# A change to a kernel

A Trainium2 kernel in raw Bass. Each change is traced through the code before it is run; then its result is given, and at the end why.

## The inputs

From the reference program:

~~~python
D_MODEL = 1024
BATCH = 1
SEQ = 512
DEPTH = 2
DEC_BATCH = 1
DEC_SEQ = 64
PAST_LEN = 128
CHUNK = 64
LEFT_CHUNKS = 8
BAND_PAST = LEFT_CHUNKS * CHUNK
BAND = BAND_PAST + CHUNK
N_HEADS = 16
HEAD_DIM = D_MODEL // N_HEADS
REL_CLIP = 128
N_REL = 2 * REL_CLIP + 1
CONV_WIDTH = 31
CONV_STATE = CONV_WIDTH - 1
N_GROUPS = 4
EXPERTS_PER_GROUP = 8
N_EXPERTS = N_GROUPS * EXPERTS_PER_GROUP
TOP_K_IN_GROUP = 2
D_EXPERT = D_MODEL // 4
N_MIXERS = 2
N_ATTN_LAYERS = (DEPTH + 1) // 2
N_CONV_LAYERS = DEPTH // 2
RMS_EPS = 1e-6
LN_EPS = 1e-5
KV_KEEP = min(BAND_PAST, PAST_LEN)
kernel_name = 'streaming_chunkattn_conformerconv_hmoe'
_drawn_inputs = setup_inputs
def setup_inputs(seed: int = 0) -> dict:
    key = jax.random.key(seed)
    ks = jax.random.split(key, 26)
    f32 = jnp.float32
    D = D_MODEL
    A, C, L = N_ATTN_LAYERS, N_CONV_LAYERS, DEPTH
    def nrm(k, shape, scale):
        return jax.random.normal(k, shape, f32) * scale
    return {
        'x_prompt': nrm(ks[0], (BATCH, SEQ, D), 1.0),
        'x_sample': nrm(ks[1], (DEC_BATCH, DEC_SEQ, D), 1.0),
        'cache_attn_k': nrm(ks[2], (A, DEC_BATCH, KV_KEEP, N_HEADS, HEAD_DIM), 1.0),
        'cache_attn_v': nrm(ks[3], (A, DEC_BATCH, KV_KEEP, N_HEADS, HEAD_DIM), 1.0),
        'cache_conv': nrm(ks[4], (C, DEC_BATCH, CONV_STATE, D), 0.5),
        'norm_mix': 1.0 + nrm(ks[5], (L, D), 0.05),
        'norm_ffn': 1.0 + nrm(ks[6], (L, D), 0.05),
        'norm_final': 1.0 + nrm(ks[7], (D,), 0.05),
        'w_qkv': nrm(ks[8], (A, D, 3 * D), D ** -0.5),
        'w_o': nrm(ks[9], (A, D, D), D ** -0.5),
        'rel_table': nrm(ks[10], (A, N_HEADS, N_REL), 0.5),
        'w_pw1': nrm(ks[11], (C, D, 2 * D), D ** -0.5),
        'b_pw1': nrm(ks[12], (C, 2 * D), 0.02),
        'w_dw': nrm(ks[13], (C, CONV_WIDTH, D), CONV_WIDTH ** -0.5),
        'b_dw': nrm(ks[14], (C, D), 0.02),
        'ln_g': 1.0 + nrm(ks[15], (C, D), 0.05),
        'ln_b': nrm(ks[16], (C, D), 0.02),
        'w_pw2': nrm(ks[17], (C, D, D), D ** -0.5),
        'b_pw2': nrm(ks[18], (C, D), 0.02),
        'w_group': nrm(ks[19], (L, D, N_GROUPS), D ** -0.5),
        'b_group': nrm(ks[20], (L, N_GROUPS), 0.01),
        'w_router': nrm(ks[21], (L, D, N_EXPERTS), D ** -0.5),
        'b_router': nrm(ks[22], (L, N_EXPERTS), 0.01),
        'w_gate': nrm(ks[23], (L, N_EXPERTS, D, D_EXPERT), D ** -0.5),
        'w_up': nrm(ks[24], (L, N_EXPERTS, D, D_EXPERT), D ** -0.5),
        'w_down': nrm(ks[25], (L, N_EXPERTS, D_EXPERT, D), D_EXPERT ** -0.5),
    }
def setup_inputs(seed=0):
    import zlib
    import numpy as np
    out = dict(_drawn_inputs(seed))
    spreads = {}
    factors = {'ln_b': 2.939}
    for name, (base, spread) in spreads.items():
        noise = np.random.default_rng([zlib.crc32(name.encode()), seed]).standard_normal(out[name].shape)
        drawn = base * np.exp(spread * noise) if base else spread * noise
        out[name] = __import__('jax').numpy.asarray(drawn.astype(out[name].dtype))
    for name, factor in factors.items():
        out[name] = (out[name] * factor).astype(out[name].dtype)
    return out
~~~

## The kernel

This version passes the check below. Parts that the changes do not touch are left out, as marked.

~~~python
from contextlib import ExitStack
import concourse.bass as bass
from concourse import mybir
F32 = mybir.dt.float32
I32 = mybir.dt.int32
ALU = mybir.AluOpType
ACT = mybir.ActivationFunctionType
AX = mybir.AxisListType
P = 128
ROWS64 = 64
BIG = 3.0e38
class Steps:
    def __init__(self, engine, sem):
        self.engine, self.sem, self.base, self.count = engine, sem, 0, 0
# ... lines 15 to 28 left out
def encoder(nc, x_prompt, x_sample, cache_attn_k, cache_attn_v, cache_conv,
# ... lines 30 to 34 left out
    DEC = x_sample.shape[1]
    TOKENS = SEQ + DEC
    TILES = SEQ // P + 1
    rows = [P] * (TILES - 1) + [DEC]
    C = D // P
# ... lines 40 to 45 left out
    GROUPS = w_group.shape[2]
    EXPERTS = w_router.shape[2]
    PER_GROUP = EXPERTS // GROUPS
# ... lines 49 to 57 left out
    RC = GROUPS + EXPERTS
# ... lines 59 to 67 left out
    with ExitStack() as ctx:
# ... lines 69 to 72 left out
        psum = ctx.enter_context(nc.psum_tensor("bank", [P, 8, 512], F32))
        bank = [psum[:, i, :] for i in range(8)]
# ... lines 75 to 90 left out
        router_w = sb("router_w", [P, C, RC])
        router_b = sb("router_b", [P, RC])
        logits = sb("logits", [P, TILES, RC])
# ... lines 94 to 98 left out
        pen = sb("pen", [P, GROUPS])
        held = sb("held", [P, 2, EXPERTS])
        hot = sb("hot", [P, 2, TILES, EXPERTS])
        picked = sb("picked", [P, TILES, EXPERTS])
        before = sb("before", [P, TILES, EXPERTS])
        tok = sb("tok", [P, 11, TILES])
        gexp = sb("gexp", [P, TILES, GROUPS])
        down_iota = sb("down_iota", [P, EXPERTS])
# ... lines 107 to 166 left out
        part = cut(ring[:, 0, :], [W3, W3] + [TOKENS + DEC, KCOLS, (TILES + 1) * P] * 2 + [2 * SEQ])
# ... lines 168 to 172 left out
        part = cut(ring[:, 1, :], [C * D, HEADS * WIN])
# ... lines 174 to 177 left out
        part = cut(work[:], [PROBS * 2 * SEQ, 2 * 2 * P, 2 * P, EXT + 1])
# ... lines 179 to 186 left out
        part = cut(work[:], [D, D, D, D, FE, FE, FE, D])
# ... lines 188 to 193 left out
        part = cut(work[:], [2 * C * P, 2 * C * P, SPAN, SPAN, TOKENS])
# ... lines 195 to 205 left out
        part = cut(rest, [C * NV, C * STATE, NV, NV, C * 2 * STATE] + [OUTS] * 4)
# ... lines 207 to 227 left out
        dve_steps = sem("dve_steps"); act_steps = sem("act_steps"); pool_steps = sem("pool_steps")
# ... lines 229 to 235 left out
        proj_mm = sem("proj_mm"); proj_ev = sem("proj_ev")
        route_mm = sem("route_mm"); gates_max = sem("gates_max"); gates_exp = sem("gates_exp"); picks = sem("picks"); ranks = sem("ranks"); summed = sem("summed")
        routed = sem("routed"); ranked = sem("ranked"); placed = sem("placed"); far_routed = sem("far_routed")
        far_first = sem("far_first"); far_scattered = sem("far_scattered"); further_known = sem("further_known"); b2_in = sem("b2_in")
        tabbed = sem("tabbed"); tabled = sem("tabled"); x_out = sem("x_out"); gathered = [sem(f"gathered{j}") for j in range(TILES)]
# ... lines 241 to 264 left out
        def norm_act(act, steps, n, j):
            r = rows[j]
# ... lines 267 to 271 left out
        def norm_dve(dve, steps, n, j):
            r = rows[j]
            dve.wait_ge(rooted, TILES * n + j + 1)
            steps.done(nc.vector.reciprocal(ss[0:r, 2, j:j + 1], ss[0:r, 1, j:j + 1]))
            if j == 0:
                dve.wait_ge(gain_in, 16 * (n + 1))
            wait_x(dve, n, j)
            out = (xf if n % 2 else xn)[0:r, j, :]
            nc.vector.scalar_tensor_tensor(out, x[0:r, j, :], ss[0:r, 2, j:j + 1], gain[0:r, 0, :], ALU.mult,
                                           ALU.mult).then_inc(normed, 1)
        TURN_BANKS = ((0, 1), (2, 7))
        def turn_pe(pe, n, j):
            r, at = rows[j], TILES * n + j
            pe.wait_ge(normed, at + 1)
            if at >= 2:
                pe.wait_ge(turn_ev_a, at - 1)
                pe.wait_ge(turn_ev_d, at - 1)
            src = xf_pc if n % 2 else xn_pc
            for c in range(C):
                b = bank[TURN_BANKS[at % 2][c // 4]]
                mm = nc.tensor.transpose(b[:, (c % 4) * P:(c % 4) * P + r], src[0:r, j, c, :],
                                         ident[0:r, 0:r])
            mm.then_inc(turned, 1)
        def turn_copy(eng, copy, n, j, half, done):
            r, at = rows[j], TILES * n + j
            if n == 1 and j == 0:
                for s in range(2):
                    eng.wait_ge(kv_out[s], 64 * PAIRS // 2 + 16)
            eng.wait_ge(turned, at + 1)
            src = bank[TURN_BANKS[at % 2][half]][:].rearrange("p (c t) -> p c t", c=4)
            dst = xw if n % 2 else xt
            copy(dst[:, 4 * half:4 * half + 4, j * P:j * P + r], src[:, :, 0:r]).then_inc(done, 1)
        def turn_act(act, n, j):
            turn_copy(act, nc.scalar.copy, n, j, 0, turn_ev_a)
        def turn_dve(dve, n, j):
            turn_copy(dve, nc.vector.tensor_copy, n, j, 1, turn_ev_d)
        def norms_pe(pe, n):
            for j in range(TILES):
                turn_pe(pe, n, j)
        def norms_act(act, steps, n):
            for j in range(TILES + 1):
                if j >= 1 and n % 2:
                    turn_act(act, n, j - 1)
                if j < TILES:
                    norm_act(act, steps, n, j)
                if j >= 1 and n % 2 == 0 and n < 2 * LAYERS:
                    turn_act(act, n, j - 1)
        def norms_dve(dve, steps, n):
            for j in range(TILES + 2):
                if n > 0 and j < TILES:
                    combine_dve(dve, steps, n // 2 - 1, j)
                if 1 <= j <= TILES:
                    norm_dve(dve, steps, n, j - 1)
                if j >= 2 and n < 2 * LAYERS:
                    turn_dve(dve, n, j - 2)
        def wait_x(eng, n, j):
            if n == 0:
                eng.wait_ge(x_in[j], 16)
            elif n % 2:
                eng.wait_ge(proj_ev, 2 * TILES * (n // 2) + 2 * (j + 1))
            else:
                eng.wait_ge(combined, TILES * (n // 2 - 1) + j + 1)
        def broadcast(row):
            return bass.AP(row.tensor, row.offset, [[0, P], [1, row.shape[-1]]])
        def xt_tile(c, j):
            return xt[:, c, j * P:j * P + rows[j]]
        def project_pe(pe, l, act_t, w, ready):
            LAST = TILES - 1
            def half(j, h, between):
                at = 2 * TILES * l + 2 * j + h
                if 2 * j + h >= 2:
                    pe.wait_ge(proj_ev, at - 1)
                for c in range(C):
                    if c == C // 2:
                        between()
                    if ready is not None and j == h == 0:
                        pe.wait_ge(ready, c + 1)
                    mm = nc.tensor.matmul(bank[3 + h][0:rows[j], :], act_t[:, c, j * P:j * P + rows[j]],
                                          w[:, c, h * HALF:(h + 1) * HALF], start=c == 0, stop=c == C - 1)
                mm.then_inc(proj_mm, 1)
# ... lines 352 to 357 stand in the diff
                        if c == C - 1:
                            mm.then_inc(proj_mm, 1)
            for j in range(LAST):
# ... lines 361 to 379 stand in the diff
        def project_dve(dve, steps, l, bias_row):
            LAST = TILES - 1
            def add(j, h):
                dve.wait_ge(proj_mm, 2 * TILES * l + 2 * j + h + 1)
                r, cols = rows[j], slice(h * HALF, (h + 1) * HALF)
# ... lines 385 to 419 stand in the diff
        def step(t):
            i = t - 1
            if i < 0:
                return None, DEC, KEEP + DEC, SEQ, SEQ
            return i, P, (i + 1) * P, i * P, 0
        SC_LEAD = 1
        PT_LEAD = 3
        HT = TOKENS // 2
        def attn_pe(pe):
            def project(n, s, k, piece):
                def chunk(b, w, h):
                    for c in range(C):
                        mm = nc.tensor.matmul(bank[b][:, 0:HT], wa[s][:, w, c, :], xt[:, c, h * HT:(h + 1) * HT],
                                              start=c == 0, stop=c == C - 1)
                    return mm
                if piece == "q0":
                    pe.wait_ge(wa_in[s], 64 * (k + 1))
                    pe.wait_ge(v_ev, n)
                    chunk(0, 0, 0).then_inc(q_mm, 1)
                if piece == "q1":
                    pe.wait_ge(v4_ev, n)
                    chunk(1, 0, 1).then_inc(q_mm, 1)
                if piece == "k0":
                    pe.wait_ge(q_ev, 2 * n + 1)
                    chunk(0, 1, 0).then_inc(k_mm, 1)
                if piece == "k1":
                    pe.wait_ge(q_ev, 2 * n + 2)
                    chunk(1, 1, 1).then_inc(k_mm, 1)
                if piece == "kc":
                    pe.wait_ge(os_ev, n)
                    pe.wait_ge(krow_ev, n)
                    nc.tensor.transpose(bank[2][:, P:2 * P], kcache[:, s, :], ident[:, :]).then_inc(small_mm, 1)
                if piece in ("v0", "v1"):
                    part = int(piece[1])
                    if part == 0:
                        pe.wait_ge(k_ev, 2 * n + 1)
                    for j in (2 * part, 2 * part + 1):
                        for c in range(C):
                            mm = nc.tensor.matmul(bank[0][:, j * P:(j + 1) * P], xt_tile(c, j), wa[s][:, 2, c, :],
                                                  start=c == 0, stop=c == C - 1)
                    if part == 1:
                        mm.then_inc(v_mm, 1)
                if piece == "v4":
                    pe.wait_ge(k_ev, 2 * n + 2)
                    for c in range(C // 2):
                        for e in range(2):
                            mm = nc.tensor.matmul(bank[1][e * DEC:(e + 1) * DEC, 0:P], xt_tile(2 * c + e, TILES - 1),
                                                  wa[s][:, 2, 2 * c + e, :], start=c == 0, stop=c == C // 2 - 1)
                            if c == C // 2 - 1:
                                mm.then_inc(v4_mm, 1)
            def scores(n, s, t):
                i, q, nk, q0, k0 = step(t)
                g = n * STEPS + t
                if t == 0:
                    pe.wait_ge(q_ev, 2 * n + 2)
                    pe.wait_ge(k_ev, 2 * n + 2)
                    pe.wait_ge(small_ev, n + 1)
                pe.wait_ge(score_free, g + SC_LEAD)
                for h in range(2):
                    hd = slice(h * HD, (h + 1) * HD)
                    mm = nc.tensor.matmul(bank[3 + h][:, 0:nk], qt[s][hd, q0:q0 + P], kt[s][hd, k0:k0 + nk],
                                          start=True, stop=True)
                mm.then_inc(score_mm, 1)
            def turn(n, t):
                i, q, nk, q0, k0 = step(t)
                g = n * STEPS + t
                pe.wait_ge(probs, g + 1)
                pe.wait_ge(pt_ev, g + PT_LEAD)
                for h in range(2):
                    for j in range((nk + P - 1) // P):
                        m = min(P, nk - j * P)
                        if i is None and h == j == 0:
                            nc.tensor.matmul(bank[5][:, 0:q], prob[0:q, t % PROBS, h, 0:P], ident[0:q, 0:q],
                                             start=True, stop=True)
                            continue
                        mm = nc.tensor.transpose(bank[5 + h][0:m, j * q:(j + 1) * q],
                                                 prob[0:q, t % PROBS, h, j * P:j * P + m], ident[0:q, 0:q])
                mm.then_inc(pt_mm, 1)
            def values(n, s, k, t):
                i, q, nk, q0, k0 = step(t)
# ... lines 500 to 575 left out
            for j in range(TILES):
                turn_pe(pe, 0, j)
# ... lines 578 to 649 left out
        def attn_dve(dve, steps):
# ... lines 651 to 664 left out
            def add_bias(n, t):
# ... lines 666 to 676 left out
                else:
                    near = min(nk, WIN)
                    far = nk - near
                    if far:
                        V.tensor_tensor(prob[0:q, b, :, 0:far], psum[0:q, 3:5, 0:far],
                                        here(0, 1).to_broadcast([q, 2, far]), ALU.add)
# ... lines 683 to 685 left out
                V.tensor_reduce(soft[0:q, b, 0, :], prob[0:q, b, :, 0:nk], AX.X, ALU.max, negate=True).then_inc(maxed, 1)
            def normalise(n, t):
# ... lines 688 to 691 left out
                for h in range(2):
                    ins = V.tensor_scalar(prob[0:q, b, h, 0:nk], prob[0:q, b, h, 0:nk], soft[0:q, b, 2, h:h + 1], None,
                                          ALU.mult)
# ... lines 695 to 707 left out
                    if t == 1:
                        sample_copy(n)
                    if t + 2 < STEPS:
                        add_bias(n, t + 2)
                    if more and t in (1, 2):
                        key_copy(n + 1, s2, t - 1)
                if more:
                    value_copy(n + 1, s2, k2)
                    value4_copy(n + 1, s2, k2)
                prompt_copy(n)
            dve.sem_inc(score_free, SC_LEAD)
            for begins_free in (op_ev, *(x for m in (base, *extras) for x in (m.xt_ev_d, m.y_ev_d, m.hid))):
                dve.sem_inc(begins_free, FREE)
            value_copy(0, 0, 0, 3)
            value4_copy(0, 0, 0, 4)
            for h in range(2):
                key_copy(0, 0, h)
            dve.wait_ge(bias_masked, 1)
            PER = 2 * STEPS + 2
            with dve.Fori(0, PAIRS // 2 - 1) as it:
                steps.enter(it, PER)
                for s in range(2):
                    pair(2 * it + s, s, it, True)
            steps.leave(PAIRS // 2 - 1, PER)
            for s in range(2):
                pair(PAIRS - 2 + s, s, PAIRS // 2 - 1, s == 0)
        def cols(n):
            return dyn(n * P, P)
        def heads2d(a):
            return a.rearrange("t h d -> t (h d)")
        def attn_sync(sp):
            wq = w_qkv[0].rearrange("(p c) n -> p c n", c=C)
            def load(n, s):
                for w in range(3):
                    sp.dma_start(wa[s][:, w, :, :], wq[:, :, dyn(w * D + n * P, P)]).then_inc(wa_in[s], 16)
                sp.dma_start(kcache[:, s, :], heads2d(cache_attn_k[0, 0])[:, cols(n)]).then_inc(wa_in[s], 16)
            def load_v(n, s):
                sp.dma_start(vv[s][:, TILES, :], heads2d(cache_attn_v[0, 0])[:, cols(n)]).then_inc(vc_in[s], 16)
            sp.dma_start(wa[0][:, 2, :, :], wq[:, :, 2 * D:2 * D + P]).then_inc(wv_in, 16)
            for w in range(2):
                sp.dma_start(wa[0][:, w, :, :], wq[:, :, w * D:w * D + P]).then_inc(wa_in[0], 16)
            sp.wait_ge(rel_ext, 1)
            sp.dma_start(bias_rows.rearrange("(i c) h m -> (c h) i m", c=COPIES),
                         rel_sb[:, 0:EXT].unsqueeze(1).to_broadcast([P, P // COPIES, EXT])).then_inc(bias_in, 16)
            sp.dma_start(kcache[:, 0, :], heads2d(cache_attn_k[0, 0])[:, 0:P]).then_inc(wa_in[0], 16)
            load_v(0, 0)
            sp.wait_ge(bias_in, 16)
            sp.dma_start(bias, bass.AP(bias_rows.tensor, P - 1, [[HEADS * EXT - 1, P], [EXT, HEADS], [1, WIN]])).then_inc(bias_in, 16)
            load(1, 1)
            load_v(1, 1)
            sp.dma_start(wo_sb, w_o[0].rearrange("(c p) n -> p c n", p=P)).then_inc(wo_in, 16)
            with sp.Fori(0, PAIRS // 2 - 1) as it:
                for s in range(2):
                    n = 2 * it + s
                    sp.wait_ge(v4_mm, 2 * (n + 1))
                    sp.wait_ge(small_mm, n + 1)
                    load(n + 2, s)
                    sp.wait_ge(os_mm, n + 1)
                    load_v(n + 2, s)
        def attn_pool(pool):
            def store(n, s):
                pool.wait_ge(krow_ev, n + 1)
                pool.wait_ge(v_ev, n + 1)
                pool.wait_ge(v4_ev, n + 1)
                for src, dst in ((k_rows[:, s, 0, :], kp_out[0, 0]), (vv[s][:, TILES - 2, :], vp_out[0, 0])):
                    pool.dma_start(heads2d(dst)[:, cols(n)], src).then_inc(kv_out[s], 16)
                for src, dst in ((k_rows[0:DEC, s, 1, :], ks_out[0, 0]), (vv[s][0:DEC, TILES - 1, :], vs_out[0, 0])):
                    pool.dma_start(heads2d(dst)[KEEP - DEC:KEEP, cols(n)], src).then_inc(kv_out[s], 16)
            pool.wait_ge(bias_in, 32)
            pool.memset(bias[0:CHUNK, :, WIN - CHUNK:WIN], -BIG).then_inc(bias_masked, 1)
            zeros = lambda a: gain[:, 1, :].unsqueeze(1).to_broadcast([P, a, D])
            pool.dma_start(x_over.rearrange("(a p) d -> p a d", p=P), zeros(OPAIRS)).then_inc(zeros_in, 16)
            y_rows = y_sorted.rearrange("(a p) d -> p a d", p=P)
            few = SLOTS // P // PAIRS
            rest_rows = slice(PAIRS * few, SLOTS // P)
            for s in range(2):
                pool.dma_start(y_rows[:, rest_rows, s * HALF:(s + 1) * HALF],
                               zeros(SLOTS // P - PAIRS * few)[:, :, 0:HALF]).then_inc(base.y_out[s], 16)
            with pool.Fori(0, PAIRS // 2) as it:
                for s in range(2):
# ... lines 788 to 801 stand in the diff
                    pe.wait_ge(tabled, TILES * l + j - 1)
            for c in range(C):
                mm = nc.tensor.matmul(logits_at(j), xw[:, c, j * P:j * P + rows[j]], router_w[:, c, :],
                                      start=c == 0, stop=c == C - 1)
            mm.then_inc(route_mm, 1)
        def ranks_pe(pe, l, j):
            out = bank[6][:, j * EXPERTS:(j + 1) * EXPERTS]
            last = j == TILES - 1
            pe.wait_ge(picks, TILES * l + j + 1)
            if j >= 1:
                pe.wait_ge(summed, (TILES - 1) * l + j)
                pe.wait_ge(placed, TILES * l + j)
                nc.tensor.matmul(out, ones[:], before[:, j, :], start=True, stop=False)
            nc.tensor.matmul(out, lower[:], picked[:, j, :], start=j == 0, stop=True).then_inc(ranked, 1)
            if last:
                nc.tensor.matmul(bank[7][:, 0:EXPERTS], ones[:], before[:, j, :], start=True, stop=False)
                nc.tensor.matmul(bank[7][:, 0:EXPERTS], ones[:], picked[:, j, :], start=False, stop=True).then_inc(ranks, 1)
        def table_pe(pe, l, j):
            r, out = rows[j], bank[5][:, RC:RC + EPAIRS]
            pe.wait_ge(routed, TILES * l + j + 1)
            for k in range(2):
                for e in range(2):
                    mm = nc.tensor.matmul(out[e * CAP:(e + 1) * CAP, :], rank_hot[0:r, k, :], expert_tok[0:r, k, e::2],
                                          start=k == 0, stop=k == 1)
                    if k == 1:
                        mm.then_inc(tabbed, 1)
        def router_act(act, l):
            act.wait_ge(gates_max, 2 * l + 1)
            nc.scalar.activation(gexp[:], gexp[:], ACT.Exp).then_inc(gates_exp, 1)
            act.wait_ge(gates_max, 2 * l + 2)
            nc.scalar.activation(tok[:, 6, :], tok[:, 6, :], ACT.Exp).then_inc(gates_exp, 1)
        def choose_dve(dve, steps, l, j, part):
            V, do, r = nc.vector, steps.done, rows[j]
            t = lambda i: tok[0:r, i, j:j + 1]
            lg, le = logits[0:r, j, 0:GROUPS], logits[0:r, j, GROUPS:RC]
            kept, second_of, some = held[0:r, 0, :], held[0:r, 1, :], cand[0:r, :]
            few = down_iota[0:r, EXPERTS - GROUPS:EXPERTS]
            if part == 0:
                dve.wait_ge(route_mm, TILES * l + j + 1)
                do(V.tensor_tensor(logits[0:r, j, :], logits_at(j), router_b[0:r, :], ALU.add))
                do(V.tensor_reduce(t(0), lg, AX.X, ALU.max))
                do(V.scalar_tensor_tensor(some[:, 0:GROUPS], lg, t(0), few, ALU.is_equal, ALU.mult))
                do(V.tensor_reduce(t(1), some[:, 0:GROUPS], AX.X, ALU.max))
# ... lines 845 to 856 stand in the diff
            do(V.tensor_reduce(t(5), some, AX.X, ALU.max))
            if j >= 2:
                dve.wait_ge(summed, (TILES - 1) * l + j)
            V.scalar_tensor_tensor(picked[0:r, j, :], down_iota[0:r, :], t(5), hot[0:r, 0, j, :], ALU.is_equal,
                                   ALU.add).then_inc(picks, 1)
            do(V.tensor_scalar(hot[0:r, 1, j, :], down_iota[0:r, :], t(5), None, ALU.is_equal))
            if j == 0:
                V.tensor_copy(before[:, 1, :], picked[:, 0, :]).then_inc(summed, 1)
            elif j < TILES - 1:
                V.tensor_tensor(before[:, j + 1, :], before[:, j, :], picked[:, j, :], ALU.add).then_inc(summed, 1)
        def slots_dve(dve, steps, l, j):
            V, do, r = nc.vector, steps.done, rows[j]
            do(V.tensor_scalar(expert_tok[0:r], hot[0:r, :, j, :], token_no[0:r, j:j + 1], None, ALU.mult))
            dve.wait_ge(ranked, TILES * l + j + 1)
            do(V.tensor_copy(rank_sb[:, j, :], bank[6][:, j * EXPERTS:(j + 1) * EXPERTS]))
            dve.sem_inc(placed, 1)
            do(V.tensor_tensor(at_slot[0:r, :, j, :], hot[0:r, :, j, :],
                               rank_sb[0:r, j, :].unsqueeze(1).to_broadcast([r, 2, EXPERTS]), ALU.mult))
            do(V.tensor_reduce(slot_f[0:r, :, j], at_slot[0:r, :, j, :], AX.X, ALU.add))
            V.tensor_tensor(rank_hot[0:r], r_iota[0:r, :].unsqueeze(1).to_broadcast([r, 2, CAP]),
                            slot_f[0:r, :, j].unsqueeze(2).to_broadcast([r, 2, CAP]), ALU.is_equal).then_inc(routed, 1)
        def table_dve(dve, steps, l, j):
            V, do, here = nc.vector, steps.done, bank[5][:, RC:RC + EPAIRS]
            dve.wait_ge(tabbed, 2 * (TILES * l + j + 1))
            if j == 0:
                do(V.tensor_copy(held_tok[:], here))
            else:
                do(V.tensor_tensor(held_tok[:], held_tok[:], here, ALU.add))
            if j == TILES - 1:
                do(V.tensor_scalar(no_tok[:], held_tok[:], 0.0, float(2 * SLOTS), ALU.is_equal, ALU.mult))
                do(V.scalar_tensor_tensor(tok_at[:], held_tok[:], -1.0, no_tok[:], ALU.add, ALU.add))
                do(V.tensor_tensor(slot_at[:], slot_no[:], no_tok[:], ALU.add))
            dve.sem_inc(tabled, 1)
        def router_dve(dve, steps, l):
            V, do = nc.vector, steps.done
            def over_tiles(a):
                return a.unsqueeze(1).to_broadcast([P, TILES, EXPERTS])
            rank = rank_sb[:]
            dve.wait_ge(ranks, l + 1)
            dve.wait_ge(routed, TILES * (l + 1))
            do(V.tensor_tensor(qcmp, bank[7][:, 0:EXPERTS].unsqueeze(2).to_broadcast([P, EXPERTS, MAXQ]),
                               qrow[:].unsqueeze(1).to_broadcast([P, EXPERTS, MAXQ]), ALU.is_gt))
            do(V.tensor_reduce(more_tiles[:], qcmp, AX.X, ALU.add))
            do(V.tensor_tensor_scan(ends[:, 1:1 + EXPERTS], more_tiles[:], zero_e[:], 0.0, ALU.add, ALU.add))
            do(V.scalar_tensor_tensor(shift[:], ends[:, 0:EXPERTS], float(CAP), more_row[:], ALU.mult, ALU.add))
            do(V.tensor_tensor(place[:, 0, :, :], rank, over_tiles(first_row[:]), ALU.add))
            do(V.scalar_tensor_tensor(place[:, 1, :, :], rank, float(CAP), over_tiles(shift[:]), ALU.is_ge, ALU.mult))
            do(V.tensor_tensor(place[:, 0, :, :], place[:, 0, :, :], place[:, 1, :, :], ALU.add))
            do(V.tensor_tensor(at_slot[:], hot[:], place[:, 0, :, :].unsqueeze(1).to_broadcast([P, 2, TILES, EXPERTS]),
                               ALU.mult))
            do(V.tensor_reduce(slot_f[:], at_slot[:], AX.X, ALU.add))
            do(V.tensor_copy(slot[:], slot_f[:]))
            do(V.scalar_tensor_tensor(far_f[:], slot_f[:], float(EXPERTS * CAP), far_row[:, 0:2 * TILES].rearrange(
                "p (k j) -> p k j", k=2), ALU.is_lt, ALU.mult))
            do(V.tensor_tensor(far_f[:], far_f[:], slot_f[:], ALU.add))
            V.tensor_scalar(far_slot[:], far_f[:], float(-EXPERTS * CAP), None, ALU.add).then_inc(far_routed, 1)
            do(V.tensor_tensor(ocmp[:], orow[:].unsqueeze(2).to_broadcast([P, OVER, EXPERTS]),
                               ends[:, 1:1 + EXPERTS].unsqueeze(1).to_broadcast([P, OVER, EXPERTS]), ALU.is_ge))
            do(V.tensor_reduce(oexp[:], ocmp[:], AX.X, ALU.add))
            do(V.tensor_scalar(over_expert[:], oexp[:], float(EXPERTS - 1), None, ALU.min))
            do(V.tensor_scalar(ofew[:], orow[:, 0:OVER:2], ends[:, EXPERTS:EXPERTS + 1], None, ALU.is_lt))
            do(V.tensor_reduce(opairs[:], ofew[:], AX.X, ALU.add))
            do(V.tensor_copy(over_count[:], opairs[:]))
            do(V.tensor_copy(over_total[:], ends[:, EXPERTS:EXPERTS + 1]))
            dve.sem_inc(further_known, 1)
            far = far_row[:, 0:2 * TILES].rearrange("p (k j) -> p k j", k=2)
            for part, op in ((early_slot, ALU.is_ge), (late_slot, ALU.is_lt)):
                do(V.scalar_tensor_tensor(far_f[:], slot_f[:], float(EARLY_PAIRS * P), far, op, ALU.mult))
                do(V.tensor_tensor(part[:], far_f[:], slot_f[:], ALU.add))
            dve.sem_inc(further_known, 1)
            V.tensor_tensor(gexp[:], logits[:, :, 0:GROUPS], tok[:, 0, :].unsqueeze(2).to_broadcast([P, TILES, GROUPS]),
                            ALU.subtract).then_inc(gates_max, 1)
            V.tensor_tensor(tok[:, 6, :], tok[:, 4, :], tok[:, 2, :], ALU.subtract).then_inc(gates_max, 1)
            dve.wait_ge(gates_exp, 2 * l + 1)
            do(V.tensor_reduce(tok[:, 7, :], gexp[:], AX.X, ALU.add))
            dve.wait_ge(gates_exp, 2 * l + 2)
            do(V.tensor_scalar(tok[:, 8, :], tok[:, 6, :], 1.0, None, ALU.add))
            do(V.tensor_tensor(tok[:, 8, :], tok[:, 8, :], tok[:, 7, :], ALU.mult))
            do(V.reciprocal(gate_w[:, 0, :], tok[:, 8, :]))
            do(V.tensor_tensor(gate_w[:, 1, :], gate_w[:, 0, :], tok[:, 6, :], ALU.mult))
        def experts_pool(pool, l):
# ... lines 938 to 944 left out
            def far_rows(j, k):
                pool.indirect_dma_start(x_over, bass.IndirectOffsetOnAxis(far_slot[0:rows[j], k, j:j + 1], 0),
                                        xf[0:rows[j], j, :], None, bounds_check=OVER * CAP - 1, oob_is_err=False).then_inc(
# ... lines 948 to 982 left out
        def y_rows_in(pool, j, k, part):
            pool.indirect_dma_start(y_at[k][j][0:rows[j], :], None, y_sorted,
                                    bass.IndirectOffsetOnAxis(part[0:rows[j], k, j:j + 1], 0),
# ... lines 986 to 994 left out
        def combine_dve(dve, steps, l, j):
            r = rows[j]
            dve.wait_ge(gathered[j], landed(j, l + 1))
            steps.done(nc.vector.scalar_tensor_tensor(x[0:r, j, :], y_at[0][j][0:r, :], gate_w[0:r, 0, j:j + 1],
                                                      x[0:r, j, :], ALU.mult, ALU.add))
            nc.vector.scalar_tensor_tensor(x[0:r, j, :], y_at[1][j][0:r, :], gate_w[0:r, 1, j:j + 1],
                                           x[0:r, j, :], ALU.mult, ALU.add).then_inc(combined, 1)
# ... lines 1002 to 1041 left out
        def ex_hid_dve(dve, m, i, s):
            dve.wait_ge(m.silu, i + 1)
            nc.vector.tensor_tensor(hid, sg, bank[2 + s][:, FE:2 * FE], ALU.mult).then_inc(m.hid, 1)
# ... lines 1045 to 1123 left out
        def first_loads(sp, l, s):
# ... lines 1125 to 1130 left out
            if s == 1:
                def x_store(j):
                    sp.wait_ge(normed, TILES * (2 * l + 1) + j + 1)
                    sp.dma_start(x_rows[j * P:j * P + rows[j], :], xf[0:rows[j], j, :]).then_inc(x_out, 16)
# ... lines 1135 to 1144 left out
        def experts_sync(sp, l):
            if l == 1:
                sp.wait_ge(proj_ev, 2 * TILES * (l + 1))
# ... lines 1148 to 1283 left out
        def conv_act(act, steps):
# ... lines 1285 to 1304 left out
            def products(n, s, some):
                for m in some:
# ... lines 1307 to 1372 left out
        def conv_dve(dve, steps):
# ... lines 1374 to 1379 left out
            def gated(n, s, h):
# ... lines 1381 to 1385 left out
                if h == 0:
                    V.scalar_tensor_tensor(u[s][:, STATE:STATE + GT], bank[0][:, 0:GT], a, sig[:, 0:GT],
                                           ALU.add, ALU.mult).then_inc(glu_done, 1)
                    return
                V.scalar_tensor_tensor(u[s][:, STATE + GT:STATE + SEQ], bank[2][:, 0:SEQ - GT], a, sig[:, GT:SEQ], ALU.add,
                                       ALU.mult)
                V.scalar_tensor_tensor(u[s][:, SPAN - DEC:SPAN], bank[2][:, SEQ - GT:GT], a, sig[:, SEQ:TOKENS],
                                       ALU.add, ALU.mult).then_inc(glu_done, 1)
                dve.wait_ge(glu_done, 2 * n + 2 + GLU_LEAD)
            def taps(n, s, more):
# ... lines 1396 to 1399 left out
                steps.done(V.tensor_scalar(acc[0], src(first), w(first), cvec[s][:, TAPS:TAPS + 1], ALU.mult, ALU.add))
                steps.behind(V.tensor_scalar(acc[1], src(first + 1), w(first + 1), None, ALU.mult))
                for t in range(first + 2, TAPS - 1):
                    a = acc[(t - first) % 2]
                    steps.behind(V.scalar_tensor_tensor(a, src(t), w(t), a, ALU.mult, ALU.add))
# ... lines 1405 to 1410 left out
                for out, cut_, m in outs:
                    ins = V.scalar_tensor_tensor(out, u[s][:, t + cut_.start:t + cut_.stop], w(t), a[:, cut_], ALU.mult, ALU.add)
# ... lines 1413 to 1429 left out
            for k in range(LAST_PE):
                t = LAST_SIDE + k
                ins = V.tensor_scalar(diag[k], ident[:], chan[:, C - 1, t:t + 1], None, ALU.mult)
# ... lines 1433 to 1449 left out
            for c in range(C):
                V.tensor_tensor(dw[:, c, :], dw[:, c, :], sig[:], ALU.mult).then_inc(scaled, 1)
# ... lines 1452 to 1456 left out
        def _(sp):
            sp.dma_start(rel_sb[:, P - 1:P - 1 + WIN],
                         rel_rev[0, :, 0:WIN].unsqueeze(0).to_broadcast([COPIES, HEADS, WIN])).then_inc(rel_in, 16)
            for j in range(TILES):
                src = x_prompt[0, j * P:(j + 1) * P, :] if j < TILES - 1 else x_sample[0]
                sp.dma_start(x[0:rows[j], j, :], src).then_inc(x_in[j], 16)
# ... lines 1463 to 1465 left out
            for l in range(LAYERS):
# ... lines 1467 to 1470 left out
                for src, dst in ((w_group[l], router_w[:, :, 0:GROUPS]), (w_router[l], router_w[:, :, GROUPS:RC])):
                    sp.dma_start(dst, src.rearrange("(p c) n -> p c n", c=C)).then_inc(small_in, 16)
                for src, dst in ((b_group[l], router_b[:, 0:GROUPS]), (b_router[l], router_b[:, GROUPS:RC])):
# ... lines 1474 to 1487 left out
            for j in range(TILES):
                sp.wait_ge(normed, TILES * 2 * LAYERS + j + 1)
                dst = y_prompt[0, j * P:(j + 1) * P, :] if j < TILES - 1 else y_sample[0]
                sp.dma_start(dst, xn[0:rows[j], j, :]).then_inc(out_done, 16)
            sp.wait_ge(out_done, 16 * (TILES + 2))
        @block.gpsimd
        def _(pool):
# ... lines 1495 to 1498 left out
            for t, fill, cmp, pat, mult, b in ((ident, 1.0, ALU.not_equal, [[-1, P]], 1, 0),):
                steps.done(pool.memset(t[:], 0.0))
                pool.affine_select(out=t[:], in_=t[:], compare_op=cmp, fill=fill, base=b, pattern=pat,
                                   channel_multiplier=mult).then_inc(consts, 1)
            pool.wait_ge(rel_in, 16)
            pool.tensor_copy(rel_sb[:, 0:P - 1], rel_sb[:, P - 1:P].to_broadcast([P, P - 1])).then_inc(rel_ext, 1)
# ... lines 1505 to 1518 left out
            steps.done(pool.tensor_copy(down_iota[:], down_i[:]))
            steps.done(pool.tensor_copy(orow[:], up_i[:, 0:OVER]))
            steps.done(pool.tensor_scalar(first_row[:], up_i[:, 0:EXPERTS], float(CAP), None, ALU.mult))
            steps.done(pool.tensor_scalar(more_row[:], down_iota[:], -1.0, float(CAP), ALU.add, ALU.mult))
            steps.done(pool.tensor_scalar(qrow[:], orow[:, 1:1 + MAXQ], float(CAP), None, ALU.mult))
            for t in (zero_e, hot, picked, tok):
# ... lines 1525 to 1604 left out
~~~

## The check

Each version is built for the chip and then run in the instruction-level simulator with its race detector on. The run must end, and the outputs must be finite and agree with the reference within bounds. A version can fail by a data race, a semaphore race, a deadlock, NaN or inf, wrong values, a read of memory that it has not written, or a refusal by the build. The simulator fills memory that was never written with NaN and refuses most reads of bytes that still belong to an earlier tile.

## Change 1, to the kernel above

~~~diff
--- before.py
+++ after.py
@@ -352,6 +352,12 @@
             def both_halves():
                 pe.wait_ge(proj_ev, 2 * TILES * l + 2 * LAST - 1)
                 for c in range(C):
+                    if c == C // 2:
+                        ranks_pe(pe, l, LAST - 2)
+                    if c == C // 2 + 1:
+                        table_pe(pe, l, LAST - 3)
+                    if c == C // 2 + 2:
+                        turn_pe(pe, 2 * l + 1, LAST - 1)
                     for h in range(2):
                         mm = nc.tensor.matmul(bank[3][h * DEC:(h + 1) * DEC, :], act_t[:, c, SEQ:TOKENS],
                                               w[:, c, h * HALF:(h + 1) * HALF], start=c == 0, stop=c == C - 1)
@@ -361,19 +367,17 @@
                 half(j, 0, lambda: None)
                 if j >= 3:
                     table_pe(pe, l, j - 3)
+                if j >= 2:
+                    ranks_pe(pe, l, j - 2)
                 if j >= 1:
                     turn_pe(pe, 2 * l + 1, j - 1)
                 half(j, 1, lambda: logits_pe(pe, l, j - 1) if j >= 1 else None)
-                if j >= 1:
-                    ranks_pe(pe, l, j - 1)
             both_halves()
-            table_pe(pe, l, LAST - 3)
-            turn_pe(pe, 2 * l + 1, LAST - 1)
             logits_pe(pe, l, LAST - 1)
+            table_pe(pe, l, LAST - 2)
             turn_pe(pe, 2 * l + 1, LAST)
             logits_pe(pe, l, LAST)
             ranks_pe(pe, l, LAST - 1)
-            table_pe(pe, l, LAST - 2)
             table_pe(pe, l, LAST - 1)
             ranks_pe(pe, l, LAST)
             table_pe(pe, l, LAST)
@@ -385,35 +389,37 @@
                 src = bank[3][h * DEC:(h + 1) * DEC, :] if j == LAST else bank[3 + h][0:r, :]
                 nc.vector.tensor_tensor(x[0:r, j, cols], x[0:r, j, cols], src, ALU.add).then_inc(proj_ev, 1)
             for j in range(TILES):
+                if j == LAST:
+                    turn_dve(dve, 2 * l + 1, j - 1)
+                    table_dve(dve, steps, l, j - 3)
+                    slots_dve(dve, steps, l, j - 2)
                 if bias_row is not None:
                     r = rows[j]
                     steps.done(nc.vector.tensor_tensor(x[0:r, j, :], x[0:r, j, :], bias_row[0:r, :], ALU.add))
                 add(j, 0)
                 if j == LAST:
                     add(j, 1)
-                    turn_dve(dve, 2 * l + 1, j - 1)
-                    table_dve(dve, steps, l, j - 3)
-                    slots_dve(dve, steps, l, j - 2)
+                    choose_dve(dve, steps, l, j - 1, 0)
                     norm_dve(dve, steps, 2 * l + 1, j)
-                    choose_dve(dve, steps, l, j - 1, 0)
+                    choose_dve(dve, steps, l, j - 1, 1)
                     turn_dve(dve, 2 * l + 1, j)
-                    choose_dve(dve, steps, l, j - 1, 1)
+                    choose_dve(dve, steps, l, j - 1, 2)
                     continue
                 if j >= 1:
                     turn_dve(dve, 2 * l + 1, j - 1)
                     if j >= 3:
                         table_dve(dve, steps, l, j - 3)
-                    for part in range(2):
+                    for part in range(3):
                         choose_dve(dve, steps, l, j - 1, part)
                 add(j, 1)
                 norm_dve(dve, steps, 2 * l + 1, j)
                 if j >= 2:
                     slots_dve(dve, steps, l, j - 2)
-            for part in range(2):
-                choose_dve(dve, steps, l, LAST, part)
-                if part == 0:
-                    table_dve(dve, steps, l, LAST - 2)
-                    slots_dve(dve, steps, l, LAST - 1)
+            choose_dve(dve, steps, l, LAST, 0)
+            table_dve(dve, steps, l, LAST - 2)
+            slots_dve(dve, steps, l, LAST - 1)
+            choose_dve(dve, steps, l, LAST, 1)
+            choose_dve(dve, steps, l, LAST, 2)
             table_dve(dve, steps, l, LAST - 1)
             slots_dve(dve, steps, l, LAST)
             table_dve(dve, steps, l, LAST)
@@ -788,14 +794,16 @@
                     store(2 * it + s, s)
                     pool.dma_start(y_rows[:, dyn((2 * it + s) * few, few), :], zeros(few)).then_inc(zeros_in, 16)
         def logits_at(j):
-            return bank[4 if j == TILES - 1 else 5][0:rows[j], 0:RC]
+            return bank[4 if j >= TILES - 2 else 5][0:rows[j], 0:RC]
         def logits_pe(pe, l, j):
             pe.wait_ge(turn_ev_a, TILES * (2 * l + 1) + j + 1)
             pe.wait_ge(turn_ev_d, TILES * (2 * l + 1) + j + 1)
             if j == 0:
                 pe.wait_ge(small_in, 64 * (l + 1))
             if j == TILES - 1:
-                pe.wait_ge(proj_ev, 2 * TILES * l + 2 * j)
+                pe.wait_ge(picks, TILES * l + j - 1)
+            elif j == TILES - 2:
+                pe.wait_ge(proj_ev, 2 * TILES * l + 2 * (j + 1))
             elif TILES * l + j >= 1:
                 pe.wait_ge(picks, TILES * l + j)
                 if j >= 2:
@@ -845,12 +853,14 @@
                 do(V.tensor_scalar(pen[0:r, :], few, t(1), -BIG, ALU.not_equal, ALU.mult))
                 return
             grouped = lambda a: a.rearrange("p (g e) -> p g e", g=GROUPS)
-            do(V.tensor_tensor(grouped(kept), grouped(le), pen[0:r, :].unsqueeze(2).to_broadcast([r, GROUPS, PER_GROUP]),
-                               ALU.add))
-            do(V.tensor_reduce(t(2), kept, AX.X, ALU.max))
-            do(V.scalar_tensor_tensor(some, kept, t(2), down_iota[0:r, :], ALU.is_equal, ALU.mult))
-            do(V.tensor_reduce(t(3), some, AX.X, ALU.max))
-            do(V.tensor_scalar(hot[0:r, 0, j, :], down_iota[0:r, :], t(3), None, ALU.is_equal))
+            if part == 1:
+                do(V.tensor_tensor(grouped(kept), grouped(le), pen[0:r, :].unsqueeze(2).to_broadcast([r, GROUPS, PER_GROUP]),
+                                   ALU.add))
+                do(V.tensor_reduce(t(2), kept, AX.X, ALU.max))
+                do(V.scalar_tensor_tensor(some, kept, t(2), down_iota[0:r, :], ALU.is_equal, ALU.mult))
+                do(V.tensor_reduce(t(3), some, AX.X, ALU.max))
+                do(V.tensor_scalar(hot[0:r, 0, j, :], down_iota[0:r, :], t(3), None, ALU.is_equal))
+                return
             do(V.scalar_tensor_tensor(second_of, hot[0:r, 0, j, :], -BIG, kept, ALU.mult, ALU.add))
             do(V.tensor_reduce(t(4), second_of, AX.X, ALU.max))
             do(V.scalar_tensor_tensor(some, second_of, t(4), down_iota[0:r, :], ALU.is_equal, ALU.mult))
~~~

### Trace

1. The hunks, in order. `SEQ = 512`, `DEC = 64`, so `TILES = 5`, `LAST = 4`, `rows = [128,128,128,128,64]`.
   - `both_halves`: inside the bank 3 accumulation, adds `ranks_pe(2)` at c=4 (bank 6), `table_pe(1)` at c=5 (bank 5) and `turn_pe(3)` at c=6.
   - `project_pe` loop and tail: `ranks_pe` moves from j-1 after the second half to j-2 before `turn_pe(j-1)`; `table_pe(2)` moves ahead of `turn_pe(4)`.
   - `project_dve`: at j=4, `turn_dve(3)`, `table_dve(1)`, `slots_dve(2)` move before the adds; `choose_dve` runs in three parts; the tail is rewritten.
   - `logits_at`/`logits_pe`: tile 3 moves from bank 5 to bank 4; waits on `proj_ev` and `picks` change, and tile 3 loses its `tabled` wait.
   - `choose_dve`: the old part 1 splits after `hot[0:r, 0, j, :]`.

2. New queues, one layer (T = turn, L = logits, R = ranks, B = table, S = slots, C = choose).
   - PE: h00 h01 | h10 T0 h11(L0) | h20 R0 T1 h21(L1) | h30 B0 R1 T2 h31(L2) | both(R2 B1 T3) | L3 B2 T4 L4 R3 B3 R4 B4.
   - DVE: a00 a01 N0 | a10 T0 C0 a11 N1 | a20 T1 C1 a21 N2 S0 | a30 T2 B0 C2 a31 N3 S1 | T3 B1 S2 a40 a41 C3.0 N4 C3.1 T4 C3.2 | C4.0 B2 S3 C4.1 C4.2 B3 S4 B4.
   - Every tile has exactly one of each, so the per-tile counts are intact.

3. Can the first trips block? R0 waits `picks` 5l+1. C0 supplies it after L0, which sits in h11, ahead of R0. DVE S0 waits `ranked` 5l+1, supplied by R0. B0 waits `routed` 5l+1 from S0, and S0 needs N2, hence h21, which is earlier on PE. R1 waits `picks` 5l+2 (C1), `summed` 4l+1 (C0) and `placed` 5l+1 (S0); all come before DVE reaches T2. L2 in h31 waits `picks` 5l+2 and `tabled` 5l+1; DVE B0 follows T2 and needs PE B0, already issued. No cycle.

4. Can `both_halves` stall inside itself? It waits `proj_ev` 10l+7, the add of (3,0). R2 waits `picks` 5l+3 (C2), `summed` 4l+2 (C1), `placed` 5l+2 (S1). S1 waits `ranked` 5l+2 from R1, before h31. B1 waits `routed` 5l+2 from S1. T3 waits `normed` for tile 3 (N3), and `turn_ev_a`, `turn_ev_d` at-1, covering turns through tile 1. None waits on the tile 4 product. DVE T3, B1 (`tabbed` 10l+4) and S2 (`ranked` 5l+3) are served at c=4..6, and a40 waits on the product's own `proj_mm`. ACT for odd n runs turn 3 before norm 4, so its wait on `proj_ev` 10l+10 is behind the turn. Closed.

5. Does the interleaving spoil the bank 3 sums? The Trainium skill's PSUM page says that a `first_mm` clears bits over the whole bank and the written quadrants, and only that bank. R2 writes bank 6. B1 writes bank 5. T3 has at = 5(2l+1)+3, which is 8 or 18, even, so banks 0 and 1. The two halves sit on partitions 0-63 and 64-127, separate quadrants. The bank 3 bits survive.

6. Does bank 6 keep its scheme? Each R has one start, on its first matmul (`start=j == 0` for R0, `start=True` on the `before` matmul for the later ones); each later tile uses new columns. Between R0 and R4 the added work touches banks 0, 1, 2, 3, 4, 5 and 7. Each R with j ≥ 1 waits `placed` 5l+j, which `slots_dve(j-1)` raises after its `do(...)` copy out of bank 6. The next read waits for `ranked`. PE and DVE therefore alternate on the bank.

7. Bank 4 now takes tile 3's logits. Could L3 overwrite an unread projection? h31 wrote bank 4 and a31 reads it; L3 waits `proj_ev` `10l + 2*(3+1)` = 10l+8, exactly the increment of a31. Later adds read bank 3 only. Closed.

8. L4 writes bank 4 again, yet its `picks` wait is 5l+4-1 = 5l+3, only C2. Tile 3's logits are read in C3.0: is that read protected? L4 also waits `turn_ev_d` for tile 4. DVE T4 raises it, after C3.0, whose read is `do(V.tensor_tensor(logits[0:r, j, :], logits_at(j), ...))`. T4 also waits `turned`, PE T4 waits `normed`, and N4 follows C3.0. The body of `Steps.done` is left out, but `placed` depends on its wait: `do(V.tensor_copy(rank_sb...))` followed by a bare `dve.sem_inc`. With that completion wait, the bank 4 read is over before L4. The weak `picks` threshold is covered by the `turn_ev_d` wait.

9. Bank 5 readers and writers. B0 follows `routed` 1, after C1's read. L2 waits `tabled` 1. B1 waits `routed` 2, and S1 follows both C2 and DVE B0, so L2's columns and B0's columns are read. B2 waits `routed` 3, and S2 follows DVE B1. B3 waits `routed` 4 from S3, after DVE B2. B4 waits `routed` 5 from S4, after DVE B3. Tile 3's logits no longer enter this bank, so losing its `tabled` wait costs nothing. In layer 1, L0 waits `picks` 5, and DVE passed layer 0's last table long before it normalised layer 1's tile 0.

10. Operands of the table matmul: S(j) overwrites `expert_tok` and `rank_hot`, read by PE B(j-1). On DVE, B1 precedes S2, B2 precedes S3 and B3 precedes S4, each with `wait_ge(tabbed, 2 * (...))`. B0 precedes S1. All overwrites are guarded.

11. Turn banks 2 and 7: T4 has at 9 or 19, odd, so banks 2 and 7. T4 waits turns through tile 2 to be copied out. R4 writes `bank[7][:, 0:EXPERTS]` after L4, which waits `turn_ev_d` of tile 4. Bank 7 is drained first.

12. Tail liveness. L3 waits turn 3's copies on ACT and DVE, both before a40. C3.0 waits `route_mm` 5l+4 from L3. B2 waits `routed` 5l+3 (S2, before a40). T4 waits N4, after C3.0. L4 waits T4 copies, R3 waits `picks` 5l+4 (C3.2) and `summed` 4l+3. DVE C4.0 needs L4; B2 needs `tabbed` 10l+6, issued; S3 needs R3. B3 waits S3. R4 waits C4.2's `picks` 5l+5, `summed` 4l+4 and `placed` 5l+4. DVE B3 needs PE B3, ahead of R4; S4 needs R4; B4 needs S4. It drains.

13. Does the three-part split lose scratch? `pen` and `cand` from C3.0 cross N4, which uses `ss`, `x`, `gain`, `xf`. `held` and `hot[...,3,:]` cross T4, a copy to `xw`. C4.0's `pen` crosses B2 and S3, which touch `held_tok`, `expert_tok`, `rank_sb`, `at_slot`, `slot_f`, `rank_hot`. C4.0 starts only after C3.2. Part 2 redefines `second_of`, `some` and `kept` at the top of the function, and every caller now passes parts 0, 1 and 2. The values are unchanged. C(j) still waits `summed` 4l+j for j ≥ 2, raised by C(j-1).

14. Semaphore order: `picks`, `summed`, `placed`, `routed`, `tabled`, `normed` and `proj_ev` each rise from DVE alone, one per tile or half in tile order; `ranked`, `tabbed` and `route_mm` from PE in tile order. `placed` and `tabled` rise only after a `do`. No threshold can be met by a different tile's increment.

15. Weighing. No count, bank or scratch fault was found. The riskiest new access is L4's write to bank 4 over tile 3's logits, closed by `pe.wait_ge(turn_ev_d, TILES * (2 * l + 1) + j + 1)` behind C3.0 on DVE. What remains is the hidden body of `Steps.done`. The forecast is a pass.

Verdict before the run: it passes the check (chance of passing: 92 in 100).

### Result

The version passed the check. It also gave the right result on a Trainium2 chip.

## Why change 1 passed

A near version failed with a data race:

~~~text
PsumBankConflict: PSUM bank conflict (core 0): DVE READ(bank) and the earlier PE WRITE(bank) both use PSUM bank 5, partitions 0-31, and nothing orders them: the earlier instruction is PE instruction #1264 and engine DVE is only synchronized with PE instructions through #1261.
Prior Instruction I-5705 :  PE Matmult out=[dt.float32@bank_set+2596:[[4096, 64], [1, 16]]] in=[dt.float32@qcmp_flat_set+160:[[256, 128], [2, 16]], dt.float32@qcmp_flat_set+64:[[256, 128], [1, 64]]] start_tensor_calc=False stop_tensor_calc=True tile_size=(128, 64) tile_position=(0, 0)  update:S[tabbed]++1
[cut]
~~~

From that version to this one:

~~~diff
--- before.py
+++ after.py
@@ -795,5 +795,5 @@
                     pool.dma_start(y_rows[:, dyn((2 * it + s) * few, few), :], zeros(few)).then_inc(zeros_in, 16)
         def logits_at(j):
-            return bank[4 if j == TILES - 1 else 5][0:rows[j], 0:RC]
+            return bank[4 if j >= TILES - 2 else 5][0:rows[j], 0:RC]
         def logits_pe(pe, l, j):
             pe.wait_ge(turn_ev_a, TILES * (2 * l + 1) + j + 1)
@@ -802,5 +802,7 @@
                 pe.wait_ge(small_in, 64 * (l + 1))
             if j == TILES - 1:
-                pe.wait_ge(proj_ev, 2 * TILES * l + 2 * j)
+                pe.wait_ge(picks, TILES * l + j - 1)
+            elif j == TILES - 2:
+                pe.wait_ge(proj_ev, 2 * TILES * l + 2 * (j + 1))
             elif TILES * l + j >= 1:
                 pe.wait_ge(picks, TILES * l + j)
~~~

The weakest place is the new PE order: `logits_pe(pe, l, LAST - 1)`, then at once `table_pe(pe, l, LAST - 2)`. That table waits only for `routed` 5l+3, which `slots_dve(2)` raises before `choose_dve(3, 0)` reads tile 3's logits. Nothing makes the table matmuls wait for that read. They write bank 5, so `return bank[4 if j >= TILES - 2 else 5]...` keeps them apart by putting tile 3's logits in bank 4.

The near version kept those logits in bank 5. Its PE #1264 updates `tabbed` at element 2596 = 5 × 512 + 36, column RC of bank 5. If #1264 is the first half's closing matmul, #1261 is the last logits matmul, the one DVE waits for through `route_mm`. The DVE read is then likely the bias add in `choose_dve(3, 0)`.

In the kernel before the change, `ranks_pe(LAST - 1)` stood before this table and waited for `picks` 5l+4, raised after the read.

Bank 4 is safe too. Tile 3 waits for `proj_ev` 10l+8. Tile 4 waits for its `turn_ev_d`, raised by a DVE copy after the logits read.

The deciding rule, from the message and the Trainium skill's PSUM page, is that two engines may not use one bank and quadrant unordered, even in different columns.

The trace in hindsight. The forecast was right. Step 9 decides it in half a sentence: "Tile 3's logits no longer enter this bank". It never says that `table_pe(2)` can run during `choose_dve(3, 0)`, the overlap the near version hit. Steps 7 and 8 close bank 4 correctly.

Step 12, "both before a40", is false: only DVE's copy is; the ACT copy has no order with a40, and the drain still holds, since neither needs a40. Step 14, "one per tile or half", is false for `summed`: it rises four times per layer, since tile 4 raises none; the thresholds 4l+j match that.

Steps 8 and 14 rest on the left-out body of `Steps.done`. The passing run found no race there, which fits their assumption.

To carry over. When a PE write moves ahead of a wait, check whether any other engine's read of the same PSUM bank, even in other columns, was ordered only by that wait, and whether the bank assignment now separates them.
